# A change to a kernel

A Trainium2 kernel in raw Bass. Each change is traced through the code before it is run; then its result is given, and at the end why.

## The inputs

From the reference program:

~~~python
D_MODEL = 2048
BATCH = 1
SEQ = 256
DEPTH = 1
CHUNK = 64
MIX_WIDTH = D_MODEL
POOL_WIDTH = MIX_WIDTH // 2
POOL_WINDOWS = (2, 4, 8, 16)
POOL_GROUP = POOL_WIDTH // len(POOL_WINDOWS)
HGRN_WIDTH = MIX_WIDTH - POOL_WIDTH
HGRN_HEAD_DIM = 128
HGRN_HEADS = HGRN_WIDTH // HGRN_HEAD_DIM
IN_WIDTH = POOL_WIDTH + 4 * HGRN_WIDTH
D_FF = 4 * D_MODEL
EPS = 1e-6
GRID_W = 64
CTX_LEN = 256
N_MIXERS = 3
N_MOD = 6
NEG_INF = -1e30
D_FF_2 = 5632
FFN_CONV = 3
CHUNK_2 = 128
A_WIDTH = 2 * D_MODEL
A_GROUPS = 16
NA_HEADS = 16
NA_HEAD_DIM = D_MODEL // NA_HEADS
NA_KH_MAX = 8
NA_KW = 16
RNN_WIDTH = D_MODEL
RNN_HEADS = 16
RNN_HEAD_DIM = RNN_WIDTH // RNN_HEADS
RNN_CONV = 4
RG_C = 8.0
N_A_LAYERS = (DEPTH + N_MIXERS - 1) // N_MIXERS
N_B_LAYERS = (DEPTH + N_MIXERS - 2) // N_MIXERS
N_C_LAYERS = (DEPTH + N_MIXERS - 3) // N_MIXERS
_drawn_inputs = setup_inputs
def setup_inputs(seed=0):
    out = dict(first_inputs(seed))
    for name, value in second_inputs(seed + 1).items():
        if name != "x":
            out[name + "_2"] = value
    return out
def setup_inputs(seed=0):
    import zlib
    import numpy as np
    out = dict(_drawn_inputs(seed))
    spreads = {}
    factors = {'pool_b': 4.947,
     'ada_b_2': 2.673,
     'ffn_conv_b_2': 7.666,
     'a_g_v_2': 3.61,
     'a_b_s_2': 2.764}
    for name, (base, spread) in spreads.items():
        noise = np.random.default_rng([zlib.crc32(name.encode()), seed]).standard_normal(out[name].shape)
        drawn = base * np.exp(spread * noise) if base else spread * noise
        out[name] = jnp.asarray(drawn.astype(out[name].dtype))
    for name, factor in factors.items():
        out[name] = (out[name] * factor).astype(out[name].dtype)
    return out
~~~

## The kernel

This version passes the check below. Parts that the changes do not touch are left out, as marked.

~~~python
import concourse.bass as bass
from concourse import mybir
from contextlib import ExitStack
F32 = mybir.dt.float32
F32R = mybir.dt.float32r
I32 = mybir.dt.int32
ACT = mybir.ActivationFunctionType
ALU = mybir.AluOpType
AX = mybir.AxisListType
P = 128
T = 256
D = 2048
KT = D // P
NC = 512
MT = NC // P
UK = 2
UW = UK * NC
RING = 4
# ... lines 19 to 34 left out
G_MLP = 14
G_AV = G_MLP + 32
G_AU = G_AV + 8
G_FF = G_AU + 16
# ... lines 39 to 45 left out
ADA_PER_VEC = 32
H_A, H_F = 16, 24
S_X, S_MIX, S_X1, S_MLP, S_X2, S_ATT, S_END = range(7)
# ... lines 49 to 64 left out
def build(nc, xt, wstream, astream, adab, gains, rows, gvrow, cwp, bsp, wsT, poolw, poolp, lbl, masks, corr,
          eye_in, out):
    ctx = ExitStack()
    with ctx:
        ctx.enter_context(nc.sbuf_tensor("slab", [P, SPAN // 4], F32))
# ... lines 70 to 76 left out
        def place(name, offset, shape, dt=F32):
            return nc.alloc_sbuf_tensor_at(name, shape, dt, offset=offset)
        sem = lambda n: ctx.enter_context(nc.semaphore(n))
        KB = 1024
# ... lines 81 to 83 left out
        xs = place("xs", region(32 * KB), [P, KT, 2 * T], F32R)
        o_hs = region(32 * KB)
        hs = place("hs", o_hs, [P, KT, 2 * T], F32R)
# ... lines 87 to 90 left out
        o_vs = region(4 * KB)
        o_t = region(10 * KB)
        xn = place("xn", o_t, [P, 3, 2, T])
        rsw = place("rsw", o_t, [P, 2, P])
# ... lines 95 to 100 stand in the diff
        acc = place("acc", o_out, [P, 2, D])
        ws = place("ws", o_out, [P, 16, P])
        gate2 = place("gate2", o_out + 8 * KB, [P, D])
        vtok = place("vtok", o_v, [P, 2, AV])
# ... lines 105 to 107 left out
        zt = place("zt", o_v + 16 * KB, [P, MT, T])
        gt = place("gt", o_v + 20 * KB, [P, MT, T])
        zs = place("zs", o_v + 24 * KB, [P, 2, MT, T])
# ... lines 111 to 145 left out
        ones = place("ones", region(512), [P, P])
# ... lines 147 to 154 left out
        rs = place("rs", region(64), [P, 7, 2])
# ... lines 156 to 163 left out
        bank = [ctx.enter_context(nc.psum_tensor(f"bank{i}", [P, NC], F32)) for i in range(4)]
        mis = [ctx.enter_context(nc.psum_tensor(f"mis{i}", [P, NC], F32)) for i in range(4)]
# ... lines 166 to 181 left out
        bank_free = sem("bank_free")
        tok_ready = sem("tok_ready")
        tr_done = sem("tr_done")
        hid_hi = sem("hid_hi")
        hid_lo = sem("hid_lo")
# ... lines 187 to 197 left out
        y_ready = sem("y_ready")
# ... lines 199 to 201 left out
        ss_ready = sem("ss_ready")
        var_ready = sem("var_ready")
        sd_ready = sem("sd_ready")
        rs_ready = sem("rs_ready")
# ... lines 206 to 211 stand in the diff
        xs_hi = sem("xs_hi")
        xs_lo = sem("xs_lo")
        tile_t = sem("tile_t")
        tile_hi = sem("tile_hi")
# ... lines 216 to 256 left out
        def span_at(l):
            return 4 * T - 2 * (4 * T // LEVELS[l])
        def halves(ap, m):
            return ap.rearrange("p (n s m) -> p n s m", s=2, m=m)
# ... lines 261 to 267 stand in the diff
            if j == G_DT:
                return first_unit(j) + 10
            return G_OUT * GU + 12 if j == G_OUT else first_unit(j) + units_of(j)
        block = ctx.enter_context(nc.Block())
        @block.sync
        def _(sp):
# ... lines 274 to 283 left out
            def row(r, dst):
                sp.dma_start(dst[:, :], rows[r:r + 1, :].to_broadcast([P, D])).then_inc(row_arrived[r], 16)
            def spatial_part(g):
                sp.dma_start(ws[:, 2 * g:2 * g + 2, :], wsT[:, 2 * g:2 * g + 2, :]).then_inc(ws_arrived, 16)
            def gv_part(g):
                sp.dma_start(gvb[:, :], gvrow[0:1, g * NC:(g + 1) * NC].to_broadcast([P, NC])).then_inc(gv_arrived, 16)
# ... lines 290 to 347 left out
        def _(pe):
# ... lines 349 to 392 left out
            def token_half(src, kt0, n, last, o, b):
                slot = n % RING
                h = slice(b * P, (b + 1) * P)
                l = slice(T + b * P, T + (b + 1) * P)
                for k in range(UK):
                    c = slice(k * NC, (k + 1) * NC)
# ... lines 399 to 406 left out
            def group(j, src, token=True, wait=None, between=None, by_halves=False, second=None):
                n, units = first_unit(j), units_of(j)
                if j >= 2:
                    pe.wait_ge(bank_free, 2 * j if j == G_FF else 2 * j - 2)
                for u in range(units):
                    if wait:
                        pe.wait_ge(*wait(u))
                    if by_halves and u == units - 1:
                        last_unit(src, UK * u, n + u, [sum_bank(j, b)[:, :] for b in range(2)])
# ... lines 416 to 422 stand in the diff
                    if between:
                        between(u)
            def to_features(z, i):
# ... lines 426 to 431 left out
                elif i >= 4:
                    pe.wait_ge(tm_ready, 7 * (z - 2) + i - 4) if i > 4 else pe.wait_ge(tile_t, 2 * (z - 2) + 2)
                for k in range(2):
                    for b in range(2):
                        o = mis[i % 4][:, k * T + b * P:k * T + (b + 1) * P]
# ... lines 437 to 442 left out
            def normed(z):
                def wait(u):
                    if z < 2:
                        return xs_lo, 8 * z + u + 1
                    return (xs_lo, 16 + 7 * (z - 2) + u) if u else (tile_lo, 2 * (z - 2) + 1)
                return wait
            def entering(z):
                def between(u):
                    if u + 3 < 8:
                        to_features(z, u + 3)
                return between
# ... lines 454 to 461 stand in the diff
                                          t1[:, b, m * P:(m + 1) * P], eye[:, :])
                    if m % 2:
                        mm.then_inc(tr_done, 1)
            def level(hf, it):
                m, b = LEVELS[it - 1], mis[it % 2]
# ... lines 467 to 473 left out
                else:
                    pe.wait_ge(h_both, hf * (len(LEVELS) - 1) + it)
                    for h in range(4):
                        k = slice(h * P, (h + 1) * P)
# ... lines 478 to 480 left out
            def diagonal(hf):
# ... lines 482 to 484 left out
                for s in range(8):
                    h, tt = s // 2, s % 2
                    mm = pe.matmul(mis[2 + tt][:, h * P:(h + 1) * P], kk[:, h * T + tt * P:h * T + (tt + 1) * P],
                                   qq[:, 4 * hf + h, tt * P:(tt + 1) * P], start=True, stop=True)
                mm.then_inc(h_sc, 1)
            def turn():
                pe.wait_ge(h_evac, 2 * ITEMS)
                pe.wait_ge(bank_free, 12)
# ... lines 493 to 495 left out
            def weigh():
                pe.wait_ge(h_turned, 2)
                for hh in range(HEADS):
                    hf, h = hh // 4, hh % 4
                    c = slice(h * P, (h + 1) * P)
                    v = [vv[:, s, hh * P:(hh + 1) * P] for s in range(2)]
                    pe.matmul(mis[hf][:, c], sc[:, hf, 0, h, :], v[0], start=True, stop=True)
                    pe.matmul(mis[2 + hf][:, c], sc[:, hf, 2, h, :], v[0], start=True, stop=False)
                    mm = pe.matmul(mis[2 + hf][:, c], sc[:, hf, 1, h, :], v[1], start=False, stop=True)
                mm.then_inc(h_o, 1)
            def pool():
# ... lines 507 to 509 left out
                for e in range(POOLT):
                    for k in range(2):
                        mm = pe.matmul(mis[e // 2][:, (e % 2) * T:(e % 2 + 1) * T],
# ... lines 513 to 515 left out
            def heads_to_features(hf):
                pe.wait_ge(h_y, hf + 1)
                pe.wait_ge(mix_t, 4)
                for hh in range(4 * hf, 4 * hf + 4):
                    for b in range(2):
                        mm = pe.transpose(mis[hh // 2][:, (hh % 2) * T + b * P:(hh % 2) * T + (b + 1) * P],
                                          oo[:, b, hh * P:(hh + 1) * P], eye[:, :])
                    if hh % 2:
                        mm.then_inc(h_tr, 1)
# ... lines 525 to 532 stand in the diff
            pe.wait_ge(cst, 1)
            busy(12, ones)
            pe.wait_ge(first_arrived, 32)
            enter(0)
            work = {}
            for hf, j0 in ((0, 2), (1, 4)):
                for it in range(ITEMS):
                    work[(j0 + (it + ITEM_AT) // GU, (it + ITEM_AT) % GU)] = (hf, it)
            for j in range(G_OUT):
                def between(u, j=j):
# ... lines 543 to 549 stand in the diff
                    if (j, u) == (6, 1):
                        turn()
                    if (j, u) == (6, 3):
                        weigh()
                    if (j, u) == (8, 5):
                        pool()
                    if (j, u) == (9, 6):
                        heads_to_features(0)
                group(j, xs, token=j in (4, 5, 8, 9), wait=normed(0), between=between)
            for i in range(2 * GU):
                g, u = i // (GU // 2) % 2, i % (GU // 2) + i // GU * (GU // 2)
                if u == 0:
                    pe.wait_ge(bank_free, 2 * (G_OUT + g) - 2)
                pe.wait_ge(mix_lo, u + 1)
                token_unit(hs, UK * u, G_OUT * GU + i, u == 0, u == GU - 1, bank[2 * g:2 * g + 2])
                if i == 5:
                    heads_to_features(1)
            for g in (2, 3):
                group(G_OUT + g, hs, by_halves=g == 3)
            pe.wait_ge(mix_lo, 8)
            busy(14, eye)
# ... lines 571 to 592 stand in the diff
                def between(u, g=g):
                    if g == 0:
                        entering(2)(u)
                group(G_AV + g, xs, wait=normed(2), between=between, second=None if g else (tile_lo, 2))
# ... lines 597 to 603 stand in the diff
                                       start=True, stop=True)
                mm.then_inc(mixs_ready, 1)
            for half in range(2):
                for p in range(4):
                    g = 4 * half + p
# ... lines 609 to 615 stand in the diff
                            spatial(g)
                    group(G_AU + 8 * half + p, xs, wait=normed(2), between=between)
                for g in range(4):
# ... lines 619 to 625 stand in the diff
            enter(3)
            for c in range(3):
                ups = 8 if c < 2 else 6
                for p in range(ups):
                    group(G_FF + 12 * c + p, xs, token=False, wait=normed(3),
                          between=entering(3) if c == 0 and p == 0 else None,
                          second=None if c or p else (tile_lo, 4))
                if c < 2:
                    for g in range(4):
                        group(G_FF + 12 * c + ups + g, hs, wait=lambda u: (hid_lo, 2 * (H_F + 4 * c) + u + 1))
            hid = lambda u: (hid_lo, 2 * (H_F + 8) + u + 1)
            for i in range(2 * DTU):
                g, u = (i // 4 % 2, i % 4) if i < 8 else ((i - 8) // 2, 4 + i % 2)
                j = G_DT + g
                if u == 0:
                    pe.wait_ge(bank_free, 2 * j - 2)
                pe.wait_ge(*hid(u))
                token_unit(hs, UK * u, first_unit(G_DT) + i, u == 0, u == DTU - 1, [sum_bank(j, b) for b in range(2)])
            group(G_DT + 2, hs, wait=hid)
            j = G_DT + 3
            pe.wait_ge(bank_free, 2 * j - 2)
            for u in range(2):
                token_unit(hs, UK * u, first_unit(j) + u, u == 0, False, [sum_bank(j, b) for b in range(2)])
            for u in range(2, DTU):
                pe.wait_ge(lo_ready, first_unit(j) + u + 1)
                mm = token_half(hs, UK * u, first_unit(j) + u, u == DTU - 1, sum_bank(j, 0)[:, :], 0)
            mm.then_inc(half_ready, 1)
            for u in range(2, DTU):
                token_half(hs, UK * u, first_unit(j) + u, u == DTU - 1, sum_bank(j, 1)[:, :], 1).then_inc(unit_used, 1)
        @block.scalar
        def _(act):
# ... lines 657 to 664 left out
            def square_sum(dst, src, total):
# ... lines 666 to 668 left out
                act.activation(dst, src, ACT.Square, accum_out=total).then_inc(sq_step, 1)
            def split(n):
# ... lines 671 to 676 left out
                act.activation(whi[:, slot, :], raw[:, slot, :], ACT.Copy).then_inc(hi_ready, 1)
            def body(j, evac, after=None, done=0, last=True):
                units = units_of(j)
                for i in range(units):
                    if i == units - 1 and evac:
                        evac()
                    if i >= done and (last or i < units - 1):
                        split(first_unit(j) + RING + i)
                    if after:
                        after(i)
            def sqrt_table():
                act.activation(cell(), one[:, :], ACT.Sqrt)
            def sums_read(s):
                act.activation(cell(), one[:, :], ACT.Copy).then_inc(ss_ready, 1)
            def root(s):
                act.wait_ge(var_ready, s + 1)
                act.activation(sd[:, s, :], var[:, s, :], ACT.Sqrt, bias=eps[:, :], scale=1.0 / D
                               ).then_inc(sd_ready, 1)
            def feature_tmp(z, i):
# ... lines 696 to 700 left out
                for k in range(2):
                    t = 2 * i + k
                    ins = act.activation(t1[:, i % 2, k * T:(k + 1) * T], mis[i % 4][:, k * T:(k + 1) * T], ACT.Identity,
                                         scale=geff[:, t:t + 1], bias=mod[:, 2 * (z - 2), t:t + 1])
                ins.then_inc(tm_ready, 1)
            def scaled_features(z, j, after):
                for i in range(8):
                    act.wait_ge(xt_done, 8 * z + i + 1)
                    for k in range(2):
                        t = 2 * i + k
                        ins = act.activation(xs[:, t, 0:T], mis[i % 4][:, k * T:(k + 1) * T], ACT.Copy,
                                             scale=gain[:, z, t:t + 1])
                    ins.then_inc(xs_hi, 1)
                    after(i)
                    if 2 <= i < 2 + RING:
                        split(first_unit(j) + RING + i - 2)
            def features(z, j, first=None):
                act.wait_ge(xt_done, 8 * z + 1)
                for k in range(2):
                    o = t1[:, 0, k * T:(k + 1) * T]
                    act.activation(o, mis[0][:, k * T:(k + 1) * T], ACT.Identity, scale=geff[:, k:k + 1],
                                   bias=mod[:, 2 * (z - 2), k:k + 1]).then_inc(tile_t, 1)
                    act.wait_ge(tile_t, 2 * (z - 2) + k + 1)
                    act.activation(xs[:, k, 0:T], o, ACT.Copy).then_inc(tile_hi, 1)
                for i in range(8):
                    if 0 < i < 7:
                        feature_tmp(z, i + 1)
                    if i:
                        act.wait_ge(tm_ready, 7 * (z - 2) + i)
                        act.activation(xs[:, 2 * i:2 * i + 2, 0:T], tiles(t1[:, i % 2, :]), ACT.Copy).then_inc(xs_hi, 1)
                    if i == 0:
                        feature_tmp(z, 1)
                    if first:
                        first(i)
                    if 2 <= i < 2 + RING:
# ... lines 736 to 742 stand in the diff
                act.wait_ge(bank_free, 4 * hf + 4)
                if hf:
                    act.wait_ge(h_ff, 1)
                act.activation(sgf[:, :], fg[:, 4 * hf:4 * hf + 4, :], ACT.Sigmoid).then_inc(h_sg, 1)
            def both(hf, it):
# ... lines 748 to 753 left out
                for a in range(2):
                    ins = act.activation(o[:, :, :, a, :], k[:, :, a, :, a, :], ACT.Copy)
# ... lines 756 to 759 left out
            def head_squares(hf):
                act.wait_ge(h_og, hf + 1)
                c = slice(hf * NC, (hf + 1) * NC)
                act.activation(sq8[:, :, c], oo[:, :, c], ACT.Square).then_inc(h_sq, 1)
                sqrt_table()
            def head_roots(hf):
                act.wait_ge(h_ss, hf + 1)
                h4 = slice(4 * hf, 4 * hf + 4)
                act.activation(hv[:, :, h4], hv[:, :, h4], ACT.Sqrt, bias=eps[:, :], scale=1.0 / HD).then_inc(h_sd, 1)
# ... lines 769 to 773 left out
            def mix_heads(i):
                act.wait_ge(h_tr, i + 1)
                for k in range(2):
                    hh = 2 * i + k
                    ins = act.activation(hs[:, 8 + hh, 0:T], mis[i][:, k * T:(k + 1) * T], ACT.Copy,
                                         scale=pp[:, 2, hh:hh + 1])
# ... lines 780 to 801 left out
            for j in range(G_OUT):
                def after(i, j=j):
                    if (j, i) == (0, 4):
                        root(S_X)
                    if (j, i) == (1, 0):
                        act.wait_ge(rsb_made, 1)
                        act.activation(rsb[:, :], mis[3][:, 0:T], ACT.Copy).then_inc(rsb_ready, 1)
# ... lines 809 to 815 left out
                    if (j, i) == (6, 1):
                        act.wait_ge(h_turn, 1)
                        for c in range(2):
                            act.activation(vv[:, 1, c * NC:(c + 1) * NC], mis[c][:, :], ACT.Copy).then_inc(h_turned, 1)
# ... lines 820 to 840 left out
                def evac(j=j):
# ... lines 842 to 846 left out
                    act.wait_ge(rs_ready, S_X + 1)
                    act.wait_ge(bank_free, 2 * j)
                    act.wait_ge(unit_used, evac_at(j))
                    for b in range(2):
                        act.activation(dst[:, b, :], bank[2 * (j % 2) + b][:, :], kind, scale=rs[:, S_X, b:b + 1]
                                       ).then_inc(bank_free, 1)
                body(j, evac if j in (4, 5, 8, 9) else None, after=after, done=RING if j == 0 else 0)
            def mix_squares(g):
# ... lines 855 to 857 left out
                for b in range(2):
                    if g == 3 and b == 0:
                        act.wait_ge(half_ready, 1)
                    elif g == 3:
                        act.wait_ge(unit_used, evac_at(j))
                    square_sum(t0[:, b, :], bank[2 * (j % 2) + b][:, :], ssq[:, S_MIX, b, g:g + 1])
                if g == 3:
                    sums_read(S_MIX)
            for g in range(4):
                def after(i, g=g):
# ... lines 868 to 877 left out
                body(G_OUT + g, (lambda g=g: mix_squares(g)) if g else None, after=after, last=g < 3)
            root(S_MIX)
            split(first_unit(G_MLP) + RING - 1)
            scaled_features(1, G_MLP, lambda i: None)
# ... lines 882 to 898 stand in the diff
                    square_sum(wide[:, 0:NC], acc[:, b, g * NC:(g + 1) * NC], ssq[:, S_MLP, b, g:g + 1])
                if g == 3:
                    sums_read(S_MLP)
            for q in range(4):
# ... lines 903 to 922 stand in the diff
                         last=not (q == 3 and g == 3))
            root(S_MLP)
            for c in range(4):
# ... lines 926 to 929 left out
            root(S_X2)
            split(first_unit(G_AV) + RING - 1)
            features(2, G_AV)
            def gelu_v(j, g):
                act.wait_ge(unit_used, evac_at(j))
                for b in range(2):
                    dst = vtok[:, b, g * NC:(g + 1) * NC]
                    act.activation(dst, bank[2 * (j % 2) + b][:, :], ACT.Gelu_apprx_tanh).then_inc(bank_free, 1)
                    act.wait_ge(bank_free, 2 * j + b + 1)
                    square_sum(t0[:, b, :], dst, ssv[:, b, g:g + 1])
            for g in range(8):
                body(G_AV + g, lambda: gelu_v(G_AV + g, g), done=RING if g == 0 else 0)
            act.activation(cell(), one[:, :], ACT.Copy).then_inc(ssv_ready, 1)
            act.wait_ge(var_v, 1)
            act.activation(rv[:, :], rv[:, :], ACT.Sqrt, bias=eps[:, :], scale=1.0 / AV).then_inc(sd_v, 1)
# ... lines 945 to 951 stand in the diff
            def gated_squares(s, g, before):
                for b in range(2):
                    act.wait_ge(gx_ready, before + 2 * g + b + 1)
# ... lines 955 to 957 left out
            for half in range(2):
                for p in range(4):
                    g = 4 * half + p
                    body(G_AU + 8 * half + p, lambda: gelu_u(G_AU + 8 * half + p, g),
                         after=lambda i: hidden_hi(H_A + g - 1, 4 * (p - 1), 2) if i == 3 and p else None)
                for g in range(4):
                    def after(i, g=g):
                        if i == 3 and g == 0:
                            hidden_hi(H_A + 4 * half + 3, 12, 2)
                        if half and g == 3 and i == 5:
                            sqrt_table()
                    body(G_AU + 8 * half + 4 + g, (lambda g=g: gated_squares(S_ATT, g, 0)) if half else None,
                         after=after, last=not (half and g == 3))
            root(S_ATT)
            split(first_unit(G_FF) + RING - 1)
            features(3, G_FF)
            def low_parts(j):
                act.wait_ge(unit_used, evac_at(j))
                for m in range(MT):
                    act.activation(zs[:, j % 2, m, :], (bank, mis)[j % 2][m][:, T:], ACT.Copy).then_inc(zl_ready, 1)
            def centre(j, pair, off):
                if off == 0:
                    act.wait_ge(hid_lo, 2 * (H_F + pair))
                for b in range(2):
                    act.wait_ge(bank_free, 2 * j + b + 1)
# ... lines 983 to 997 left out
            def value(i, j, pair, tile):
                if i == 0:
                    centre(j, pair, FF2T)
                if i in (2, 3):
                    b = i - 2
                    act.wait_ge(prod_ready, pair * 2 + b + 1)
                    act.activation(hs[:, tile + 2 * b:tile + 2 * b + 2, 0:T], tiles(t1[:, b, :]), ACT.Copy
                                   ).then_inc(hid_hi, 1)
            for c in range(3):
                ups = 8 if c < 2 else 6
                for p in range(ups // 2):
                    j, pair = G_FF + 12 * c + 2 * p, 4 * c + p
                    body(j, None, after=lambda i: value(i, j - 1, pair - 1, 4 * (p - 1)) if p else None,
                         done=RING if j == G_FF else 0)
# ... lines 1012 to 1014 left out
                for g in range(4):
                    def after(i, g=g):
# ... lines 1017 to 1023 left out
            for b in range(2):
# ... lines 1025 to 1030 left out
                act.wait_ge(rs_ready, S_END + 1 + b)
# ... lines 1032 to 1034 left out
        def _(dve):
# ... lines 1036 to 1047 left out
            def ada(k):
                v, t, half = k // ADA_PER_VEC, k % ADA_PER_VEC // 2, k % 2
# ... lines 1050 to 1054 left out
            def body(j, evac, after=None, done=0, last=True, before=None):
                units = units_of(j)
                for i in range(units):
                    if before:
                        before(i)
                    if i == units - 1 and evac:
                        evac()
                    if i >= done and (last or i < units - 1):
                        split(first_unit(j) + RING + i)
                    if (k := ada_tile(j, i)) is not None:
                        ada(k)
                    if after:
                        after(i)
            def ada_take(v, behind):
# ... lines 1069 to 1071 left out
                dve.tensor_tensor(mod[:, v, :], asum[:, :], ab[:, v, :], ALU.add).then_inc(mod_ready, 1)
            def variance(s, w):
                dve.wait_ge(ss_ready, s + 1)
                dve.tensor_reduce(var[:, s, :], ssq[:, s, :, 0:w], AX.X, ALU.add).then_inc(var_ready, 1)
            def inverse(s):
                dve.wait_ge(sd_ready, s + 1)
                dve.reciprocal(rs[:, s, :], sd[:, s, :]).then_inc(rs_ready, 1)
                dve.wait_ge(rs_ready, s + 1)
# ... lines 1080 to 1092 left out
            def first_lo(z):
                for k in range(2):
                    dve.wait_ge(tile_hi, 2 * (z - 2) + k + 1)
                    dve.tensor_tensor(xs[:, k, T:2 * T], t1[:, 0, k * T:(k + 1) * T], xs[:, k, 0:T].bitcast(F32),
                                      ALU.subtract).then_inc(tile_lo, 1)
            def features_lo(z, i):
                dve.wait_ge(xs_hi, 16 + 7 * (z - 2) + i)
                dve.tensor_tensor(xs[:, 2 * i:2 * i + 2, T:2 * T], tiles(t1[:, i % 2, :]),
                                  xs[:, 2 * i:2 * i + 2, 0:T].bitcast(F32), ALU.subtract).then_inc(xs_lo, 1)
# ... lines 1102 to 1122 left out
            def hidden_lo(hg, tile, pair):
                for m in range(2):
                    dve.wait_ge(hid_hi, 2 * hg + m + 1)
                    c = slice(tile + 2 * m, tile + 2 * m + 2)
                    dve.tensor_tensor(hs[:, c, T:2 * T], tiles(mis[pair + m][:, :]), hs[:, c, 0:T].bitcast(F32),
                                      ALU.subtract).then_inc(hid_lo, 1)
            def prep(hf):
# ... lines 1130 to 1145 left out
                dve.tensor_tensor(qe[:, :], qh, fft[:, :], ALU.mult).then_inc(h_ops, 1)
            def grow(hf, it):
# ... lines 1148 to 1162 left out
                dve.tensor_tensor(q, q, of[:, :, 0, :].to_broadcast([P, n, m]), ALU.mult).then_inc(h_ops, 1)
# ... lines 1164 to 1184 left out
            def pooled(part):
                if part == 0:
                    dve.wait_ge(bank_free, 16)
# ... lines 1188 to 1218 left out
            def gate_heads(hf):
                c = slice(hf * NC, (hf + 1) * NC)
                dve.wait_ge(bank_free, 2 * (8 + hf) + 2)
                dve.wait_ge(h_oc, 1)
                dve.tensor_tensor(oo[:, :, c], oo[:, :, c], sgt[:, :, c], ALU.mult).then_inc(h_og, 1)
# ... lines 1224 to 1245 left out
            def bounds():
# ... lines 1247 to 1250 left out
                dve.tensor_tensor(lb2[:, 1, :], lb2[:, 1, :], lbm[:, :], ALU.subtract).then_inc(lb_s, 1)
# ... lines 1252 to 1266 left out
            def scaled_out(j):
                dve.wait_ge(rsb_ready, 1)
                dve.wait_ge(bank_free, 2 * j)
                dve.wait_ge(unit_used, evac_at(j))
                f = rsb[:, :].rearrange("p (o t) -> p o t", o=1).to_broadcast([P, 2, T])
                for b in range(2):
                    dve.tensor_tensor(dsts[j](b), tiles(bank[2 * (j % 2) + b][:, :]), f, ALU.mult).then_inc(bank_free, 1)
            for j in range(G_OUT):
                def after(i, j=j):
# ... lines 1276 to 1283 left out
                    if (j, i) == (0, 5):
# ... lines 1285 to 1287 left out
                        ins.then_inc(rsw_ready, 1)
# ... lines 1289 to 1321 left out
            def take_mix(g):
                j = G_OUT + g
                for b in range(2):
                    dve.wait_ge(sq_step, SQ_MIX + 2 * g + b + 1)
                    dve.tensor_tensor(acc[:, b, g * NC:(g + 1) * NC], bank[2 * (j % 2) + b][:, :],
                                      gmix[:, g * NC:(g + 1) * NC], ALU.mult).then_inc(bank_free, 1)
            for g in range(4):
                def after(i, g=g):
# ... lines 1330 to 1338 left out
                    if i == 19:
                        dve.wait_ge(sig_ready, 1)
                        link(dve.tensor_tensor(silu_c[:, :], silu_c[:, :], sig_c[:, :], ALU.mult))
# ... lines 1342 to 1344 left out
                body(G_OUT + g, (lambda g=g: take_mix(g)) if g else None, after=after, last=g < 3)
            variance(S_MIX, 4)
            inverse(S_MIX)
            dve.wait_ge(bank_free, 2 * G_MLP)
            def joined(i):
                if i < 2:
                    normed_sum(S_MIX, i * T, T).then_inc(xn_ready, 1)
# ... lines 1352 to 1365 stand in the diff
                    dve.wait_ge(unit_used, evac_at(j))
                for b in range(2):
                    if g == 3 and b == 0:
                        dve.wait_ge(half_ready, 2)
# ... lines 1370 to 1376 stand in the diff
                    dve.tensor_tensor(o, o, gmlp[:, g * NC:(g + 1) * NC], ALU.mult).then_inc(bank_free, 1)
            for q in range(4):
# ... lines 1379 to 1396 stand in the diff
                            if q == 2:
                                dve.wait_ge(row_arrived[ROW_MLP], 16)
                            if q == 3:
                                dve.scalar_tensor_tensor(out=geff[:, :], in0=mod[:, 1, :], scalar=1.0, in1=gain[:, 2, :],
                                                         op0=ALU.add, op1=ALU.mult)
                    body(j, (lambda: take_mlp(j, g)) if q == 3 else (lambda: add_up(j, q, g)), after=after,
                         last=not (q == 3 and g == 3))
            variance(S_MLP, 4)
            inverse(S_MLP)
            dve.wait_ge(bank_free, 2 * G_AV)
            for h in range(2):
                for b in range(2):
                    o = x[:, b, h * 1024:(h + 1) * 1024]
                    dve.scalar_tensor_tensor(out=o, in0=acc[:, b, h * 1024:(h + 1) * 1024], scalar=rs[:, S_MLP, b:b + 1],
                                             in1=o, op0=ALU.mult, op1=ALU.add).then_inc(x_new, 1)
            variance(S_X2, 2)
            inverse(S_X2)
            dve.wait_ge(x_new, 4)
            features(2, lambda i: normalised(2, S_X2, i), G_AV,
                     then=lambda i: split(first_unit(G_AV) + RING - 1) if i == 0 else None)
            for g in range(8):
                body(G_AV + g, None, done=RING if g == 0 else 0,
                     after=lambda i: ada_take(3, first_unit(G_AV + 1) + RING + i) if (g, i) == (1, 7) else None)
            dve.wait_ge(ssv_ready, 1)
            dve.tensor_reduce(rv[:, :], ssv[:, :, :], AX.X, ALU.add).then_inc(var_v, 1)
            dve.wait_ge(sd_v, 1)
            link(dve.reciprocal(rv[:, :], rv[:, :]))
            def scaled_v(g):
# ... lines 1425 to 1427 left out
                for b in range(2):
                    ins = dve.scalar_tensor_tensor(out=vs[:, b, :], in0=vtok[:, b, g * NC:(g + 1) * NC],
                                                   scalar=rv[:, b:b + 1], in1=gvb[:, :], op0=ALU.mult, op1=ALU.mult)
# ... lines 1431 to 1437 stand in the diff
                        c = slice(s * T, (s + 1) * T)
                        ins = dve.scalar_tensor_tensor(out=t1[:, b, c], in0=mis[b][:, c],
                                                       scalar=bs[:, 2 * g + s:2 * g + s + 1], in1=t0[:, b, c],
                                                       op0=ALU.add, op1=ALU.mult)
                ins.then_inc(tok_ready, 1)
            def gated_last(j, g, gate):
                for b in range(2):
# ... lines 1445 to 1449 left out
                    dve.tensor_tensor(t0[:, b, :], sum_bank(j, b)[:, :], gate[:, g * NC:(g + 1) * NC], ALU.mult
                                      ).then_inc(bank_free, 1)
                    dve.wait_ge(bank_free, 2 * j + b + 1)
                    dve.tensor_tensor(o, o, t0[:, b, :], ALU.add).then_inc(gx_ready, 1)
            def gated(j, g, gate, squared):
                dve.wait_ge(unit_used, evac_at(j))
                for b in range(2):
                    dve.tensor_tensor(t0[:, b, :], sum_bank(j, b)[:, :], gate[:, g * NC:(g + 1) * NC], ALU.mult
                                      ).then_inc(bank_free, 1)
                for b in range(2):
                    o = x[:, b, g * NC:(g + 1) * NC]
                    dve.wait_ge(bank_free, 2 * j + b + 1)
                    ins = dve.tensor_tensor(o, o, t0[:, b, :], ALU.add)
                    if squared:
                        ins.then_inc(gx_ready, 1)
            for half in range(2):
                for p in range(4):
                    g, j = 4 * half + p, G_AU + 8 * half + p
                    def after(i, p=p, g=g):
# ... lines 1469 to 1475 left out
                for g in range(4):
                    j = G_AU + 8 * half + 4 + g
                    def after(i, j=j, g=g):
# ... lines 1479 to 1482 left out
                    body(j, (lambda: gated_last(j, g, gate2)) if half and g == 3 else (lambda: gated(j, g, gate2, half)),
                         after=after, last=not (half and g == 3))
# ... lines 1485 to 1491 left out
            def sums_of_parts(j, pair, off):
                for m in range(MT):
                    z = zs[:, j % 2, m, :]
                    dve.wait_ge(zl_ready, (2 * pair + (1 if off else 0)) * MT + m + 1)
                    ins = dve.tensor_tensor(z, (bank, mis)[j % 2][m][:, 0:T], z, ALU.add)
                    if m % 2:
                        ins.then_inc(bank_free, 1)
# ... lines 1499 to 1511 left out
            def gate(i, j, pair):
                if i < 2:
                    taps(i, j, pair, 0)
                elif i < 4:
# ... lines 1516 to 1518 left out
                    dve.tensor_tensor(g2, g2, zt[:, 2 * b:2 * b + 2, :], ALU.mult).then_inc(gate_ready, 1)
# ... lines 1520 to 1523 left out
            def product_lo(b, pair, tile):
                dve.wait_ge(hid_hi, 2 * (H_F + pair) + b + 1)
                c = slice(tile + 2 * b, tile + 2 * b + 2)
                dve.tensor_tensor(hs[:, c, T:2 * T], tiles(t1[:, b, :]), hs[:, c, 0:T].bitcast(F32), ALU.subtract
                                  ).then_inc(hid_lo, 1)
# ... lines 1529 to 1534 left out
            for c in range(3):
                ups = 8 if c < 2 else 6
                for p in range(ups // 2):
                    j, pair = G_FF + 12 * c + 2 * p, 4 * c + p
                    body(j, None, after=lambda i: value(i, j - 1, pair - 1, 4 * (p - 1)) if p else None,
                         done=RING if j == G_FF else 0)
# ... lines 1541 to 1543 left out
                for g in range(4):
                    jd = G_FF + 12 * c + ups + g
                    def after(i, g=g):
# ... lines 1547 to 1561 left out
            for b in range(2):
# ... lines 1563 to 1566 left out
                dve.tensor_tensor(t0[:, b, :], sum_bank(j, b)[:, :], gate5[:, last], ALU.mult).then_inc(bank_free, 1)
                dve.wait_ge(bank_free, 2 * j + b + 1)
                dve.tensor_tensor(x[:, b, last], x[:, b, last], t0[:, b, :], ALU.add).then_inc(gx_ready, 1)
                dve.wait_ge(ss_ready, S_END + 1 + b)
                dve.tensor_reduce(var[:, S_END, b:b + 1], ssq[:, S_END, b:b + 1, :], AX.X, ALU.add).then_inc(var_ready, 1)
                dve.wait_ge(sd_ready, S_END + 1 + b)
                dve.reciprocal(rs[:, S_END, b:b + 1], sd[:, S_END, b:b + 1]).then_inc(rs_ready, 1)
                dve.wait_ge(rs_ready, S_END + 1 + b)
# ... lines 1575 to 1661 left out
~~~

## The check

Each version is built for the chip and then run in the instruction-level simulator with its race detector on. The run must end, and the outputs must be finite and agree with the reference within bounds. A version can fail by a data race, a semaphore race, a deadlock, NaN or inf, wrong values, a read of memory that it has not written, or a refusal by the build. The simulator fills memory that was never written with NaN and refuses most reads of bytes that still belong to an earlier tile.

## Change 1, to the kernel above

~~~diff
--- before.py
+++ after.py
@@ -95,6 +95,8 @@
         rsb = place("rsb", o_t + KB, [P, T])
         t0 = place("t0", o_t + 2 * KB, [P, 2, NC])
         t1 = place("t1", o_t + 6 * KB, [P, 2, NC])
+        up_t = place("up_t", o_t + 2 * KB, [P, MT, T])
+        up_r = place("up_r", o_t + 6 * KB, [P, MT, T])
         gvb = place("gvb", o_t, [P, NC])
         wide = place("wide", o_vs, [P, 2 * NC])
         vs = place("vs", o_vs, [P, 2, NC])
@@ -206,6 +208,9 @@
         xn_ready = sem("xn_ready")
         xt_done = sem("xt_done")
         tm_ready = sem("tm_ready")
+        up_low = sem("up_low")
+        up_relu = sem("up_relu")
+        up_square = sem("up_square")
         rsw_ready = sem("rsw_ready")
         rsb_made = sem("rsb_made")
         rsb_ready = sem("rsb_ready")
@@ -261,7 +266,7 @@
         def tiles(ap):
             return ap.rearrange("p (a t) -> p a t", a=2)
         def sum_bank(j, b):
-            if j < G_FF:
+            if not (G_MLP <= j < G_AV or j >= G_FF):
                 return bank[2 * (j % 2) + b]
             return (bank, mis)[j % 2][b]
         def evac_at(j):
@@ -416,7 +421,7 @@
                     elif token:
                         token_unit(src, UK * u, n + u, u == 0, u == units - 1, [sum_bank(j, b) for b in range(2)],
                                    None if u else second)
-                    elif j >= G_FF:
+                    elif j >= G_MLP:
                         wide_unit(UK * u, n + u, u == 0, u == units - 1, (bank, mis)[j % 2], None if u else second)
                     else:
                         feature_unit(UK * u, n + u, u == 0, u == units - 1, 2 * (j % 2))
@@ -454,8 +459,8 @@
             def enter(z):
                 for i in range(3):
                     to_features(z, i)
-            def hidden_to_features(hg, pair):
-                pe.wait_ge(tok_ready, hg + 1)
+            def hidden_to_features(g, pair):
+                pe.wait_ge(tok_ready, g + 1)
                 for m in range(MT):
                     for b in range(2):
                         mm = pe.transpose(mis[pair + m // 2][:, (m % 2) * T + b * P:(m % 2) * T + (b + 1) * P],
@@ -525,8 +530,8 @@
             def busy(times, operand):
                 for _ in range(times):
                     pe.matmul(mis[3][:, 0:P], operand[:, :], operand[:, :], start=True, stop=True)
-            def rs_row():
-                pe.wait_ge(rsw_ready, 1)
+            def rs_row(n):
+                pe.wait_ge(rsw_ready, n)
                 for b in range(2):
                     mm = pe.matmul(mis[3][:, b * P:(b + 1) * P], rsw[:, b, :], eye[:, :], start=True, stop=True)
                 mm.then_inc(rsb_made, 1)
@@ -543,7 +548,7 @@
                     if j == 0:
                         entering(0)(u)
                         if u == 7:
-                            rs_row()
+                            rs_row(1)
                     if (j, u) in work:
                         hf, it = work[(j, u)]
                         level(hf, it) if it else diagonal(hf)
@@ -571,22 +576,18 @@
             enter(1)
             for q in range(4):
                 for p in range(4):
-                    j, hg = G_MLP + 8 * q + p, 4 * q + p
-                    def between(u, q=q, p=p, hg=hg):
+                    j = G_MLP + 8 * q + p
+                    def between(u, q=q, p=p):
                         if q == 0 and p == 0:
                             entering(1)(u)
-                        if u == 2 and p:
-                            if hg >= 3:
-                                pe.wait_ge(hid_lo, 2 * (hg - 2))
-                            hidden_to_features(hg - 1, 2 * ((hg - 1) % 2))
-                    group(j, xs, wait=normed(1), between=between)
+                            if u == 6:
+                                rs_row(2)
+                    if q == 0 and p == 1:
+                        pe.wait_ge(rsb_ready, 2)
+                    group(j, xs, token=False, wait=normed(1), between=between)
                 for g in range(4):
                     j = G_MLP + 8 * q + 4 + g
-                    def between(u, q=q, g=g):
-                        if g == 0 and u == 2:
-                            pe.wait_ge(hid_lo, 2 * (4 * q + 2))
-                            hidden_to_features(4 * q + 3, 2)
-                    group(j, hs, wait=lambda u: (hid_lo, 8 * q + u + 1), between=between, by_halves=q == 3 and g == 3)
+                    group(j, hs, wait=lambda u: (hid_lo, 8 * q + u + 1), by_halves=q == 3 and g == 3)
             busy(42, eye)
             enter(2)
             for g in range(8):
@@ -597,7 +598,7 @@
             def spatial(g):
                 pe.wait_ge(vs_ready, g + 1)
                 if g:
-                    pe.wait_ge(tok_ready, H_A + g)
+                    pe.wait_ge(tok_ready, g)
                 for b in range(2):
                     for s in range(2):
                         mm = pe.matmul(mis[b][:, s * T:(s + 1) * T], ws[:, 2 * g + s, :], vs[:, b, s * T:(s + 1) * T],
@@ -609,7 +610,7 @@
                     def between(u, p=p, g=g):
                         if u == 2 and p:
                             pe.wait_ge(hid_lo, 2 * (H_A + g - 1))
-                            hidden_to_features(H_A + g - 1, 2)
+                            hidden_to_features(g - 1, 2)
                         if u == 4:
                             if not g:
                                 pe.wait_ge(ws_arrived, 16 * 8)
@@ -619,7 +620,7 @@
                     def between(u, g=g):
                         if g == 0 and u == 2:
                             pe.wait_ge(hid_lo, 2 * (H_A + 4 * half + 3))
-                            hidden_to_features(H_A + 4 * half + 3, 2)
+                            hidden_to_features(4 * half + 3, 2)
                     group(G_AU + 8 * half + 4 + g, hs, wait=lambda u: (hid_lo, 2 * (H_A + 4 * half) + u + 1),
                           between=between, by_halves=half == 1 and g == 3)
             busy(18, eye)
@@ -736,7 +737,7 @@
                         split(first_unit(j) + RING + i - 2)
             def hidden_hi(hg, tile, pair):
                 for m in range(2):
-                    act.wait_ge(tr_done, 2 * hg + m + 1)
+                    act.wait_ge(tr_done, 2 * (hg - H_A) + m + 1)
                     act.activation(hs[:, tile + 2 * m:tile + 2 * m + 2, 0:T], tiles(mis[pair + m][:, :]), ACT.Copy
                                    ).then_inc(hid_hi, 1)
             def prep(hf):
@@ -882,17 +883,19 @@
             def x_squares(s, h):
                 for b in range(2):
                     square_sum(wide[:, :], x[:, b, h * 1024:(h + 1) * 1024], ssq[:, s, b, h:h + 1])
-            def relu2(j, hg):
+            def up_low_parts(j, hg):
                 act.wait_ge(unit_used, evac_at(j))
                 if hg:
-                    act.wait_ge(tr_done, 2 * hg)
-                for b in range(2):
-                    act.activation(t0[:, b, :], bank[2 * (j % 2) + b][:, :], ACT.Relu, scale=rs[:, S_X1, b:b + 1]
-                                   ).then_inc(bank_free, 1)
-                for b in range(2):
-                    act.wait_ge(bank_free, 2 * j + b + 1)
-                    ins = act.activation(t1[:, b, :], t0[:, b, :], ACT.Square)
-                ins.then_inc(tok_ready, 1)
+                    act.wait_ge(hid_lo, 2 * hg)
+                for m in range(MT):
+                    act.activation(up_t[:, m, :], (bank, mis)[j % 2][m][:, T:], ACT.Copy).then_inc(up_low, 1)
+            def up_squares(hg, tile):
+                act.wait_ge(up_relu, hg + 1)
+                act.activation(t0[:, :, :], t1[:, :, :], ACT.Square).then_inc(up_square, 1)
+                act.wait_ge(up_square, hg + 1)
+                for m in range(2):
+                    act.activation(hs[:, tile + 2 * m:tile + 2 * m + 2, 0:T], up_t[:, 2 * m:2 * m + 2, :], ACT.Copy
+                                   ).then_inc(hid_hi, 1)
             def y_squares(g):
                 for b in range(2):
                     act.wait_ge(y_ready, 2 * g + b + 1)
@@ -903,20 +906,23 @@
                 for p in range(4):
                     j, hg = G_MLP + 8 * q + p, 4 * q + p
                     def after(i, j=j, p=p, hg=hg):
-                        if j == G_MLP and i in (4, 5):
-                            x_squares(S_X1, i - 4)
-                            if i == 5:
+                        if j == G_MLP and i in (3, 4):
+                            x_squares(S_X1, i - 3)
+                            if i == 4:
                                 sums_read(S_X1)
+                        if j == G_MLP and i == 5:
+                            root(S_X1)
                         if j == G_MLP and i == 6:
-                            root(S_X1)
-                            act.wait_ge(rs_ready, S_X1 + 1)
-                        if i == 3 and p:
-                            hidden_hi(hg - 1, 4 * (p - 1), 2 * ((hg - 1) % 2))
-                    body(j, lambda: relu2(j, hg), after=after, done=RING if j == G_MLP else 0)
+                            act.wait_ge(rsb_made, 2)
+                            act.activation(rsb[:, :], mis[3][:, 0:T], ACT.Copy).then_inc(rsb_ready, 1)
+                        if i == 1 and p:
+                            up_squares(hg - 1, 4 * (p - 1))
+                    body(j, None, after=after, done=RING if j == G_MLP else 0)
+                    up_low_parts(j, hg)
                 for g in range(4):
                     def after(i, q=q, g=g):
-                        if i == 3 and g == 0:
-                            hidden_hi(4 * q + 3, 12, 2)
+                        if i == 1 and g == 0:
+                            up_squares(4 * q + 3, 12)
                         if q == 3 and g == 3 and i == 5:
                             sqrt_table()
                     body(G_MLP + 8 * q + 4 + g, (lambda g=g: y_squares(g)) if q == 3 else None, after=after,
@@ -945,7 +951,7 @@
             def gelu_u(j, g):
                 act.wait_ge(unit_used, evac_at(j))
                 if g:
-                    act.wait_ge(tok_ready, H_A + g)
+                    act.wait_ge(tok_ready, g)
                 for b in range(2):
                     act.activation(t0[:, b, :], bank[2 * (j % 2) + b][:, :], ACT.Gelu_apprx_tanh
                                    ).then_inc(bank_free, 1)
@@ -1352,14 +1358,34 @@
                 elif i % 2 == 0:
                     normed_sum(S_MIX, i * T, NC).then_inc(xn_ready, 2)
             features(1, joined, G_MLP, first=lambda i: split(first_unit(G_MLP) + RING - 1) if i == 0 else None)
+            def up_sums(j, hg):
+                for m in range(MT):
+                    dve.wait_ge(up_low, hg * MT + m + 1)
+                    ins = dve.tensor_tensor(up_t[:, m, :], (bank, mis)[j % 2][m][:, 0:T], up_t[:, m, :], ALU.add)
+                    if m % 2:
+                        ins.then_inc(bank_free, 1)
+            def up_relus(j, hg):
+                dve.wait_ge(bank_free, 2 * j + 2)
+                dve.wait_ge(rsb_ready, 2)
+                if hg:
+                    dve.wait_ge(up_square, hg)
+                f = rsb[:, :].rearrange("p (o t) -> p o t", o=1).to_broadcast([P, MT, T])
+                dve.scalar_tensor_tensor(out=up_r[:, :, :], in0=up_t[:, :, :], scalar=0.0, in1=f,
+                                         op0=ALU.max, op1=ALU.mult).then_inc(up_relu, 1)
+            def up_lo(hg, tile):
+                for m in range(2):
+                    dve.wait_ge(hid_hi, 2 * hg + m + 1)
+                    c = slice(tile + 2 * m, tile + 2 * m + 2)
+                    dve.tensor_tensor(hs[:, c, T:2 * T], up_t[:, 2 * m:2 * m + 2, :], hs[:, c, 0:T].bitcast(F32),
+                                      ALU.subtract).then_inc(hid_lo, 1)
             def add_up(j, q, g):
                 dve.wait_ge(unit_used, evac_at(j))
                 for b in range(2):
                     o = acc[:, b, g * NC:(g + 1) * NC]
                     if q:
-                        ins = dve.tensor_tensor(o, bank[2 * (j % 2) + b][:, :], o, ALU.add)
+                        ins = dve.tensor_tensor(o, sum_bank(j, b)[:, :], o, ALU.add)
                     else:
-                        ins = dve.tensor_copy(o, bank[2 * (j % 2) + b][:, :])
+                        ins = dve.tensor_copy(o, sum_bank(j, b)[:, :])
                     ins.then_inc(bank_free, 1)
             def take_mlp(j, g):
                 if g < 3:
@@ -1370,7 +1396,7 @@
                     elif g == 3:
                         dve.wait_ge(unit_used, evac_at(j))
                     o = acc[:, b, g * NC:(g + 1) * NC]
-                    dve.tensor_tensor(o, bank[2 * (j % 2) + b][:, :], o, ALU.add).then_inc(y_ready, 1)
+                    dve.tensor_tensor(o, sum_bank(j, b)[:, :], o, ALU.add).then_inc(y_ready, 1)
                 for b in range(2):
                     o = acc[:, b, g * NC:(g + 1) * NC]
                     dve.wait_ge(sq_step, SQ_MLP + 2 * g + b + 1)
@@ -1379,18 +1405,26 @@
                 for p in range(4):
                     j, hg = G_MLP + 8 * q + p, 4 * q + p
                     def after(i, j=j, p=p, hg=hg):
+                        if j == G_MLP and i == 4:
+                            variance(S_X1, 2)
                         if j == G_MLP and i == 5:
-                            variance(S_X1, 2)
-                        if j == G_MLP and i == 6:
                             inverse(S_X1)
-                        if i == 3 and p:
-                            hidden_lo(hg - 1, 4 * (p - 1), 2 * ((hg - 1) % 2))
+                            for b in range(2):
+                                ins = dve.tensor_scalar(rsw[:, b, :], ones[:, :], rs[:, S_X1, b:b + 1], None, ALU.mult)
+                            ins.then_inc(rsw_ready, 1)
+                        if i == 0 and p:
+                            up_relus(j - 1, hg - 1)
+                        if i == 2 and p:
+                            up_lo(hg - 1, 4 * (p - 1))
                     body(j, None, after=after, done=RING if j == G_MLP else 0)
+                    up_sums(j, hg)
                 for g in range(4):
                     j = G_MLP + 8 * q + 4 + g
                     def after(i, j=j, q=q, g=g):
-                        if i == 3 and g == 0:
-                            hidden_lo(4 * q + 3, 12, 2)
+                        if i == 0 and g == 0:
+                            up_relus(j - 1, 4 * q + 3)
+                        if i == 2 and g == 0:
+                            up_lo(4 * q + 3, 12)
                         if g == 3 and i == 4:
                             if q < 3:
                                 ada_take(q, first_unit(j) + RING + i)
@@ -1431,7 +1465,7 @@
                 ins.then_inc(vs_ready, 1)
             def spatial_gate(j, g):
                 dve.wait_ge(mixs_ready, g + 1)
-                dve.wait_ge(tr_done, 2 * (H_A + g))
+                dve.wait_ge(tr_done, 2 * g)
                 for b in range(2):
                     dve.wait_ge(bank_free, 2 * j + b + 1)
                     for s in range(2):
~~~

### Trace

1. The hunks in order.
- `up_t`, `up_r` [P,4,256] alias `t0` (o_t+2K..6K) and `t1` (o_t+6K..10K).
- New semaphores `up_low`, `up_relu`, `up_square`.
- `sum_bank`: groups 14..45 alternate `bank`/`mis`.
- `group`: non-token groups from 14 use `wide_unit`.
- `hidden_to_features`: argument renamed, `tok_ready` count.
- `rs_row(n)`: waits `rsw_ready` n, writes `mis[3]`; second call at j=14, u=6.
- PE MLP loop: transposes and their `hid_lo` waits removed, `rsb_ready` 2 added.
- `spatial`, `gelu_u`, `hidden_hi`, `spatial_gate`: `tok_ready`/`tr_done` counts rebased.
- ACT: `relu2` replaced by `up_low_parts`, `up_squares`; S_X1 work one slot earlier; second `rsb` copy.
- DVE: `up_sums`, `up_relus`, `up_lo`, second `rsw` write; `add_up`/`take_mlp` read `sum_bank`.

2. Rebased counts. The removed `relu2` gave 16 `tok_ready` and its transposes 32 `tr_done`; H_A = 16. Spatial waits drop from `H_A+g` to `g`, and `tr_done` from 2(H_A+g) to 2g. `hidden_hi(H_A+g-1)` waits 2(g-1)+m+1, matching `hidden_to_features(g-1)`. `hid_hi`/`hid_lo` still get 2 per hg, 32 in the MLP, so the H_A and H_F offsets stand. `bank_free` gets 2 per up group from `up_sums` (m=1, m=3). All consistent.

3. Up pipeline, hg=0, j=14 (even, `bank[0..3]`). ACT `up_low_parts` waits `unit_used`, copies the low halves into `up_t`, `up_low` 1..4. DVE `up_sums` waits 1..4, reads the same bank after ACT's read of it, `bank_free` 29, 30. `up_relus(14,0)` waits 30 and `rsb_ready` 2, writes `up_r`. ACT `up_squares(0,0)` waits `up_relu` 1, writes `t0`, waits `up_square` 1, copies into `hs[0:4]`. `up_lo` waits `hid_hi` 1, 2. `up_low_parts(15,1)` waits `hid_lo` 2 before overwriting `up_t`. Last: hg=15, j=41, `up_low` 61..64, `bank_free` 84, handled in j=42 at i=0,1,2. `t0[:, b]` as 512 columns equals `up_t[2b:2b+2]`, so the layout agrees. The chain closes.

4. PSUM reuse in the MLP. Group j waits `bank_free >= 2j-2`, so group j-2, the previous user of the same set, is evacuated. j=14 waits 26 = groups 0..12, but it now writes all four `bank` tiles, and group 13 (G_OUT+3) used `bank[2..3]`. Is group 13 drained? PE waits `xs_lo` 9 at u=0; that follows DVE `features(1, ...)`, issued after `dve.wait_ge(bank_free, 2 * G_MLP)` = 28. Closed through that wait, as far as the printed order shows. j=15 writes `mis[0..3]`, last used by `to_features(1, i)`; group 14 waits `xs_lo` up to 16, and `mis[3]` is covered by `pe.wait_ge(rsb_ready, 2)`.

5. `rs_row(2)` at u=6 writes `mis[3][:, 0:256]`. `to_features(1,7)` wrote `mis[3]` at u=4; its readers finish at `xs_lo` 16 (i=7). At u=6 PE has waited `normed(1)(6)` = 8+6+1 = 15 only. The first call runs at u=7, where `xs_lo` 8 covers i=7. Does `rsw_ready` 2 close it? DVE increments it in body(14) at i=5, after all of `features(1)` is issued, including the low part for i=7, which waits `xs_hi` 16 and reads the tile. In between, `inverse` does `dve.wait_ge(rs_ready, ...)` on a later DVE instruction. ACT's read of `mis[3]` is then ordered if that low part waits `xs_hi`; those lines are left out. DVE's own read precedes the incrementing instruction on a strict FIFO queue. Not shown as a fault.

6. `rsw` (o_t..+1K) and `rsb` (o_t+1K..2K) alias `xn` [P,3,2,T] (o_t..+6K), as does `up_t` in its upper 4K. PE reads `x`, not `xn`, in `to_features(1,i)`, finished before `xt_done`, hence before `xs_lo` 16. DVE writes `rsw` after its features. The `rsb` copy waits `rsb_made` 2, after PE's u=4 transposes. Later `gvb` (o_t..+2K) is loaded by DMA; its waits are left out, and it belongs to the G_AV stage, long after `up_relus(41,15)`. `rsb` stays intact through the MLP. Deadlock question at j=14: PE u=6 needs DVE i=5, whose `split(first_unit+4+5)` needs slot release by unit 5, already issued; ACT root at i=5 likewise. ACT i=6 split needs unit 6, issued before `between(6)`. i=7 needs unit 7, after `rs_row(2)`. No cycle.

7. Removed waits and `hs` reuse. `up_squares(4q+p)` overwrites `hs[4p..4p+3]`, read by down groups of q-1. `up_squares(hg-1)` at p=1 follows `up_low_parts(j-1)`, which waited `unit_used` for the group after those down groups. Closed. For q=0, the same holds against G_OUT reads.

8. Tail of the MLP. j=45 (q=3, g=3) is odd, so its sum now lives in `mis[0]`, `mis[1]`, read by `take_mlp` on DVE. After it PE runs `busy(42, eye)` into `mis[3]`, whose last reader `up_sums(41)` is covered by group 43's wait 84. Then `enter(2)` writes `mis[0..2]` by `to_features(2,i)`; its waits are left out, but its data comes from `normalised(2, ...)`, after `dve.wait_ge(bank_free, 2 * G_AV)` = 92. Drained.

9. Entry to G_AV. j=46 is even and, being outside the alternating range, uses `bank[0..1]`; j=47 uses `bank[2..3]`, last read in `up_sums(40)`. j=46 waits 90 = group 44 drained, which used `bank[0..1]`. Closed.

10. `up_low_parts(14,0)` writes `up_t` = `t0` with no `hid_lo` wait. The last earlier user of those bytes is `mix_squares` on ACT (counted by `sq_step`, awaited by `take_mix`), done before unit 7 of group 14 completes. Ordered by `unit_used`. `up_relus(14,0)` writes `t1`; z=1 features read `mis` directly on ACT, so no printed pending reader.

11. Same-engine neighbours. `up_relus` reads all of `up_t`; sums m=0 and m=2 carry no increment, and `bank_free` comes from m=1 and m=3, later on the in-order queue. ACT `Square` overwrites `up_t` after `up_relu`. `up_relus` overwrites `t1` after `up_square >= hg`. The `rsw` write reads `rs` after the wait in `inverse`. The `rsb` rewrite follows `scaled_out` reads, finished by `bank_free` long before. `x_squares` at i=3: `x` is produced in `joined`; ACT's split waits tie it to PE units, as they did at i=4. `joined` finishes all columns with `joined(6)`, and ACT's `scaled_features` waits `xt_done` 16, which needs the last `xn_ready`. Closed by that wait.

12. Values and legality. relu(z)·rs squared equals relu(rs·z)² for rs > 0; `rsb` row broadcasts tokens over partitions, as in `scaled_out`. `up_sums` has one PSUM input; `scalar_tensor_tensor` has two SBUF inputs both from partition 0 and 3-D patterns. The weight stream layout for `wide_unit` is in lines left out; the FF groups share the stream shape.

13. Weighing. No printed line gives a certain fault. The riskiest new access is `rs_row(2)` writing `mis[3]` at u=6, one `xs_lo` short, closed by `pe.wait_ge(rsw_ready, n)` behind DVE's features and `inverse`. A race there is the possible failure; the forecast is a pass.

Verdict before the run: it passes the check (chance of passing: 66 in 100).

### Result

The version read memory that it had not written, or went out of bounds.

~~~text
RuntimeError: Attempt to read data for sbuf tensor t1_59 (id: 17) accessed memory that's potentially conflicting with
  - up_r_61 (line 78, 
~~~

## Trying a fix

The message, cut after `(line 78,`, says that a read through tensor `t1` (`t1_59`) met bytes that conflict with `up_r` (`up_r_61`). `t1` and `up_r` are separate placements at `o_t + 6 * KB`. For hg=0, DVE `up_relus` writes the 4 KiB through `up_r` and raises `up_relu`; ACT `up_squares` waits for it and reads `t1[:, :, :]`. The bytes are ordered, but they belong to `up_r`. The added Square line in `up_squares` sets this off. The same line makes a second slip: it writes `t0`, while the following copies and `up_lo` read `up_t`. A repair must read and write each buffer through one tensor. Changing this line to `up_r` and `up_t` mends both slips and leaves the FFN's and attention's uses of `t0` and `t1` alone.

~~~diff
--- before.py
+++ after.py
@@ -892,5 +892,5 @@
             def up_squares(hg, tile):
                 act.wait_ge(up_relu, hg + 1)
-                act.activation(t0[:, :, :], t1[:, :, :], ACT.Square).then_inc(up_square, 1)
+                act.activation(up_t[:, :, :], up_r[:, :, :], ACT.Square).then_inc(up_square, 1)
                 act.wait_ge(up_square, hg + 1)
                 for m in range(2):
~~~

Both shapes hold 1024 elements per partition in the same order, so the Square handles the same bytes, now through the tensors that wrote them and later read them. Semaphore counts and space stay as they were. The remaining risk is a fault that the early stop hid: later reuse of these bytes by `t0`, `t1` or `xn`, the `mis[3]` handover, or values from `wide_unit`. The printed later uses write before reading, so a pass is likely. Chance of passing: 84 in 100.

The patched version passed the check.

The run confirms that the Square's names were the fault, but not that the output needed `up_t`, since neither operand was tested alone; the patched version was not run on a chip. Addresses, values and order stay, so the patch only quiets the check and gives up nothing. "A repair must read and write each buffer through one tensor" is too strong: a read must match its last write. Writing `t1` in `up_relus` would mend the read too.

## Why change 1 failed

The rule comes from the message and the statement of the check: the simulator refuses most reads through one tensor of bytes that belong to another tensor placed over them, even where offset, size and element order are identical. The removed `relu2` wrote `t0` and `t1` and read `t0` by those names, and the transposes read `t1`, so no name changed between write and read. `up_relu` and `up_square` order the accesses, so by the code only the checker objects.

The trace in hindsight. Step 3 passed over the fault. It recorded that `up_relus` "writes `up_r`" and that `up_squares` "writes `t0`", never named the operand that the Square reads, and noted that "`t0[:, b]` as 512 columns equals `up_t[2b:2b+2]`, so the layout agrees." The layouts do agree, but its closing "The chain closes" is false under this check. It took equal addresses to make two names interchangeable, although step 1 had listed the aliases.

Steps 10 and 11 repeated the slip: "`up_relus(14,0)` writes `t1`", "`up_relus` overwrites `t1`" and "`Square` overwrites `up_t`" hold for the bytes but are false by name; the code writes `up_r` and `t0`.

Step 13's "No printed line gives a certain fault" is false: the `Square` line that reads `t1` is printed in the diff. The risk ranked first there, `rs_row(2)` writing `mis[3]`, stands unchanged in the patched version, where the race detector did not report it.

To carry over. When a change places a new SBUF tensor over bytes of an existing one, check for each read that the last write of those bytes used the same tensor name; equal offset and layout do not satisfy the simulator.
